# A change to a kernel

A Trainium2 kernel in raw Bass. Each change is traced through the code before it is run; then its result is given, and at the end why.

## The inputs

From the reference program:

~~~python
D_MODEL = 2048
BATCH = 1
SEQ = 256
DEPTH = 1
DEC_BATCH = 8
DEC_SEQ = 1
PAST_LEN = 2048
PAGE_SIZE = 128
CONV_W = 4
SSD_HEAD_DIM = 64
SSD_INNER = D_MODEL // 2
SSD_HEADS = SSD_INNER // SSD_HEAD_DIM
SSD_GROUPS = 2
SSD_HPG = SSD_HEADS // SSD_GROUPS
SSD_STATE = 128
SSD_CHUNK = 128
SSD_CONV_DIM = SSD_INNER + 2 * SSD_GROUPS * SSD_STATE
GDN_DK = 128
GDN_DV = 128
GDN_VDIM = D_MODEL // 2
GDN_HEADS = GDN_VDIM // GDN_DV
GDN_CHUNK = 64
GDN_CONV_DIM = GDN_HEADS * (2 * GDN_DK + GDN_DV)
D_MIX = SSD_INNER + GDN_VDIM
IN_SPLITS = (SSD_INNER, SSD_CONV_DIM, SSD_HEADS, GDN_CONV_DIM, GDN_HEADS, GDN_HEADS, GDN_VDIM)
IN_DIM = SSD_INNER + SSD_CONV_DIM + SSD_HEADS + GDN_CONV_DIM + 2 * GDN_HEADS + GDN_VDIM
PEER_HEADS = 8
PEER_NKEYS = 128
PEER_EXPERTS = PEER_NKEYS * PEER_NKEYS
PEER_DKEY = 256
PEER_TOPK = 16
PEER_BLOCK = 128
EPS = 1e-6
kernel_name = "hymba_ssd_gdn_peer_adaln_step"
~~~

The reference program's inputs, by name, type and shape:

~~~text
x_prompt: float32 [1, 256, 2048]
x_sample: float32 [8, 1, 2048]
c_prompt: float32 [1, 2048]
c_sample: float32 [8, 2048]
state_ssd: float32 [1, 8, 16, 64, 128]
state_ssd_conv: float32 [1, 8, 3, 1536]
state_gdn: float32 [1, 8, 8, 128, 128]
state_gdn_conv: float32 [1, 8, 3, 3072]
w_ada: float32 [1, 2048, 12288]
b_ada: float32 [1, 12288]
norm1_w: float32 [1, 2048]
norm2_w: float32 [1, 2048]
w_in: float32 [1, 2048, 6688]
ssd_conv_w: float32 [1, 4, 1536]
ssd_conv_b: float32 [1, 1536]
ssd_dt_bias: float32 [1, 16]
ssd_A_log: float32 [1, 16]
ssd_D: float32 [1, 16]
ssd_norm_w: float32 [1, 1024]
gdn_conv_w: float32 [1, 4, 3072]
gdn_dt_bias: float32 [1, 8]
gdn_A_log: float32 [1, 8]
gdn_norm_w: float32 [1, 128]
w_out: float32 [1, 2048, 2048]
peer_w_q: float32 [1, 2048, 2048]
peer_sub_keys: float32 [1, 8, 2, 128, 128]
peer_u: float32 [1, 16384, 2048]
peer_v: float32 [1, 16384, 2048]
final_norm_w: float32 [2048]
~~~

## The kernel

This version passes the check below. Parts that the changes do not touch are left out, as marked.

~~~python
from contextlib import ExitStack
import concourse.bass as bass
from concourse import mybir
ALU = mybir.AluOpType
ACT = mybir.ActivationFunctionType
F32 = mybir.dt.float32
F32R = mybir.dt.float32r
BF16 = mybir.dt.bfloat16
U32 = mybir.dt.uint32
SB = 56280
AX = mybir.AxisListType.X
P = 128
D = 2048
KT = D // P
TP, TS = 256, 8
T = TP + TS
# ... lines 17 to 19 left out
CT = 36
TQ, TK, TV, TX, TB, TC = 0, 8, 16, 24, 32, 34
# ... lines 22 to 32 left out
SLOTS = 4
N_ADA1, N_CONV, N_GATE, N_OUT, N_Q = 32, CT, 16, 16, 16
# ... lines 35 to 39 left out
T_OUT = T_ADA2 + N_ADA2
# ... lines 41 to 70 left out
class Steps:
    def __init__(self, eng, sem):
        self.eng, self.sem, self.base, self.k = eng, sem, 0, 0
    def mark(self, ins):
        ins.then_inc(self.sem, 1)
        self.k += 1
    def settle(self):
        self.eng.wait_ge(self.sem, self.base + self.k)
    def link(self, ins):
        self.mark(ins)
        self.settle()
# ... lines 82 to 87 left out
def build(nc, a, o):
    with ExitStack() as ctx:
        sem_of = {}
        def sem(name):
            name = REUSED[name][0] if name in REUSED else name
            if name not in sem_of:
                sem_of[name] = ctx.enter_context(nc.semaphore(name))
            return sem_of[name]
        def past(name):
            return REUSED[name][1]
        ps = ctx.enter_context(nc.psum_tensor("ps", [P, 8, 512], F32))
        left = [0]
        at = (nc.sbuf_base + 31) // 32 * 32
        placed = [0]
        def view(off, *dims, parts=P, of=F32):
            n = 1
            for d in dims:
                n *= d
            assert off + (n if of is not BF16 else n // 2) <= SB, (off, n)
            placed[0] += 1
            v = nc.alloc_sbuf_tensor_at(f"sb{placed[0]}", [parts, n], of, offset=at + 4 * off, align_bytes=8)[:, :]
            if len(dims) == 2:
                v = v.rearrange("p (a b) -> p a b", b=dims[1])
            elif len(dims) == 3:
                v = v.rearrange("p (a b c) -> p a b c", b=dims[1], c=dims[2])
            elif len(dims) == 4:
                v = v.rearrange("p (a b c d) -> p a b c d", b=dims[1], c=dims[2], d=dims[3])
            return v
        def take(*dims, parts=P):
            n = 1
            for d in dims:
                n *= d
            off = left[0]
            left[0] += n + (n % 2)
            return view(off, *dims, parts=parts)
# ... lines 123 to 143 left out
        ident, ones, tri = cst[:, 0:128], cst[:, 128:256], cst[:, 256:384]
# ... lines 145 to 163 left out
        xT_off = left[0]
        xT = take(KT, T)
        cv_off = left[0]
        cv = take(CT, T)
        zg_off = left[0]
        zg = take(16, T)
        br_off = left[0]
        BR = take(32, TP)
        tmp_off = left[0]
        hT_off = SLOTS * KT * P
        left[0] = tmp_off
        raw, cac = take(4, RAW), take(4, CV)
        cso, csi = take(CT, 9, 3), take(CT, 8, 3)
        left[0] = zg_off
# ... lines 178 to 181 left out
        left[0] = br_off
        whi, whi_f = take_r(2, KT, P)
        wlo, _ = take_r(2, KT, P)
        left[0] = tmp_off + 6700
# ... lines 186 to 195 left out
        spr, dAr = take(T, parts=32), take(T, parts=32)
        csr = take(TP, parts=32)
        hTl = view(hT_off, KT, T, of=F32R)
        mixl = view(left[0], KT, T, of=F32R)
        tail_off = left[0]
        SR = view(left[0], 32, 3, TS)
        adasb = view(SB - 560, 512)
        h1h, h1h_f = take_r(KT, T)
        mixh = view(zg_off, KT, T, of=F32R)
        mixh_f = mixh.bitcast(F32)
        assert left[0] <= SB, left[0]
        left[0] = hT_off
        xdt, xwf = take(2, 1024), take(2, 1024)
        left[0] = tmp_off
# ... lines 210 to 212 left out
        assert left[0] <= tmp_off + 6700
        hso = take(8, 128)
        assert left[0] <= tmp_off + 6700, left[0] - tmp_off
        left[0] = hT_off
        kf, vf, kb, Dm, LT, QK, Tm, Tt = (take(4, 128) for _ in range(8))
        left[0] = tmp_off
# ... lines 219 to 221 left out
        assert left[0] <= tmp_off + 6700
        left[0] = tail_off + 1280
        stm = take(8 * 128)
        BC = take(2, 4 * 128)
        Esel, XD, dtsel, ysm = take(8, TS), take(8, TS), take(8, TS), take(TS, 8)
        bcs = view(tail_off + 1280, 4 * 128, parts=8)
        assert left[0] <= SB
        left[0] = hT_off
        gst1 = take(32, 128)
        assert left[0] <= hT_off + KT * T
# ... lines 232 to 241 stand in the diff
        Aoh_off = left[0]
        Aoh = take(2, GT, 128)
        Boh_off = left[0]
        Boh = take(2, GT, 128)
        z = take(3, TP)
        xs1 = take(KT, TS)
# ... lines 248 to 250 left out
        left[0] = Aoh_off
# ... lines 252 to 258 left out
        hs = view(Boh_off, D, parts=TS)
        x1t = view(hT_off, 2, D)
        stage = view(xT_off, 128, TG)
        left[0] = cv_off
# ... lines 263 to 284 left out
        left[0] = sqb_off
# ... lines 286 to 293 left out
        left[0] = cand_off
# ... lines 295 to 300 left out
        left[0] = sk_off
# ... lines 302 to 305 left out
        craw = view(small_off, 4, TP)
        x2 = view(tmp_off, 2, D)
        junk = view(tmp_off + 2 * D, 2, 4, 512)
        ss, rstd = view(tmp_off + 4 * D, 2, 4), view(tmp_off + 4 * D + 8, 2)
# ... lines 310 to 313 left out
        gdn_s_in = a["state_gdn"].rearrange("b h k v -> k h b v")
# ... lines 315 to 317 left out
        def _(sp):
# ... lines 319 to 321 left out
            sp.dma_start(cT, a["condT"]).then_inc(sem("ld_cond"), 16)
            def tiles(src, free, n0, count, t0=0, first=0):
                with sp.Fori(first, count // SLOTS) as i:
                    for s in range(SLOTS):
                        sp.wait_ge(free, i * SLOTS + (n0 + s - SLOTS + 1))
                        sp.dma_start(wring[:, s, :, :], src[i * SLOTS + (t0 + s)]).then_inc(landed[s], 16)
            def four(src, free, n0, t0=0):
                for s in range(SLOTS):
                    sp.wait_ge(free, n0 + s - SLOTS + 1)
                    sp.dma_start(wring[:, s, :, :], src[t0 + s]).then_inc(landed[s], 16)
            for s in range(SLOTS):
                sp.dma_start(wring[:, s, :, :], a["w_ada"][s]).then_inc(landed[s], 16)
                if s == 0:
                    sp.dma_start(cst, a["consts"]).then_inc(sem("ld_const"), 16)
                    sp.dma_start(par, a["params"]).then_inc(sem("ld_par"), 16)
                if s == 1:
                    sp.dma_start(xT, a["xT"]).then_inc(sem("ld_x"), 16)
                if s == 2:
                    sp.dma_start(wsm, a["w_small"]).then_inc(sem("ld_wsm"), 16)
                    sp.dma_start(csi, a["conv_state"]).then_inc(sem("ld_csi"), 16)
            tiles(a["w_ada"], gemm_done, 0, N_FIRST, first=1)
# ... lines 343 to 350 stand in the diff
            def expert(n, src, at):
                sp.wait_ge(lo_ready, n - SLOTS + 1)
                sp.dma_start(wring[:, at % SLOTS, :, :].rearrange("p k n -> p (k n)"), src).then_inc(landed[at % SLOTS], 16)
            def operands(i, b):
                sp.dma_start(A[:, b].rearrange("p e t -> p (e t)"), a["a_dram"][i]).then_inc(sem(f"ld_act{b}"), 16)
                sp.dma_start(Gv[:, b].rearrange("p g e t -> p g (e t)"), a["g_dram"][i]).then_inc(sem(f"ld_gate{b}"), 16)
            for u in range(SLOTS):
                expert(L_E + u, a["peer_u"][u], u)
            for u in range(NE + 3):
# ... lines 360 to 364 left out
                if u >= 3:
                    e = u - 3
                    sp.wait_ge(sem("gelu_done"), e + 1 + past("gelu_done"))
                    sp.dma_start(a["a_dram"][e // 4, :, e % 4 * TP:(e % 4 + 1) * TP], z[:, e % 3, :]).then_inc(sem(f"act_stored{e % 3}"), 16)
                if u == S_ROWS + 5:
                    sp.wait_ge(sem("hs_ready"), 4)
                    sp.dma_start(a["hs_dram"], hs[0:TS]).then_inc(sem("hs_stored"), 16)
                g = GROUP_AT.get(u - 4)
                if g is not None and g % 4 == 3:
                    sp.wait_ge(sem("g_copied"), 2 * g + 2)
                    sp.dma_start(a["g_dram"][:, :, g // 4, :].rearrange("i p (e t) -> p i e t", t=TG), stage.rearrange("p (i e) t -> p i e t", e=4)
                                 ).then_inc(sem("g_stored"), 16)
                if u == S_NORM + 4:
                    sp.wait_ge(sem("ys_ready"), 1 + past("ys_ready"))
                    sp.dma_start(o["ys"], xs2).then_inc(sem("ys_stored"), 16)
                if u == NE - 6:
                    sp.wait_ge(sem("g_stored"), 16 * (TP // TG) + past("g_stored"))
                    sp.wait_ge(sem("comb_done"), TS + past("comb_done"))
                    for r, most in enumerate((48, 48, 32)):
                        sp.wait_ge(sem(f"act_stored{r}"), most + past(f"act_stored{r}"))
                    for i in range(2):
                        operands(i, i)
            for r in range(3):
                sp.wait_ge(sem(f"act_stored{r}"), 16 * ((NE + 2 - r) // 3) + past(f"act_stored{r}"))
# ... lines 389 to 391 left out
            def next_operands(i, j):
                sp.wait_ge(sem("coef_read"), i * 2 + j + past("coef_read"))
# ... lines 394 to 399 left out
            for tb in range(2):
                for half in range(2):
                    sp.wait_ge(sem("y_ready"), 2 * tb + half + 1 + past("y_ready"))
                    sp.dma_start(o["y_p"][tb * P:(tb + 1) * P, half * (D // 2):(half + 1) * (D // 2)],
                                 x2[:, tb, half * (D // 2):(half + 1) * (D // 2)]).then_inc(sem("y_stored"), 16)
            sp.wait_ge(sem("ys_stored"), 16 + past("ys_stored"))
            sp.wait_ge(sem("y_stored"), 64 + past("y_stored"))
        @block.tensor
        def _(pe):
# ... lines 409 to 412 left out
            def mm(out, l, r, start=True, stop=True):
                return pe.matmul(out, l, r, start=start, stop=stop)
            def tr(out, in_):
                return pe.transpose(out, in_, ident[0:in_.shape[0], 0:in_.shape[0]])
# ... lines 417 to 477 left out
            with pe.Fori(0, N_GATE // SLOTS) as i:
                for s in range(SLOTS):
# ... lines 480 to 483 left out
                    mm(ps[:, 4 + (s + 1) % 2, 0:T], ones, sqb[:, s, :]).then_inc(sem("sq_used"), 1)
# ... lines 485 to 550 left out
            for j in range(4):
                tr(ps[0:8, 0, j * 128:(j + 1) * 128], cv[:, TB + j, TP:T]).then_inc(sem("bc_ps"), 1)
# ... lines 553 to 561 left out
            with pe.Fori(0, 4) as i:
                pe.wait_ge(sem("kf_ready"), i * 2 + 2)
                pe.wait_ge(sem("kb_ready"), i + 1)
                pe.wait_ge(sem("gdn_free"), i + 1)
# ... lines 566 to 584 left out
                for l in range(1, LV):
# ... lines 586 to 594 left out
                    if l < LV - 1:
                        for p in range(4):
                            last = mm(ps[:, 4, p * 128:(p + 1) * 128], Tt[:, p, :], Xb[:, p, :])
                        last.then_inc(sem("tm_ps"), 1)
                    for p in range(4):
                        last = mm(ps[:, 1, p * 128:(p + 1) * 128], Xb[:, p, :], Tt[:, p, :])
# ... lines 601 to 605 left out
                for h in range(2):
                    last = mm(ps[:, 0, h * 128:(h + 1) * 128], Tt[:, 2 * h, :], Rv[:, 2 * h, :])
# ... lines 608 to 611 left out
                for h in range(2):
                    last = mm(ps[:, 1, h * 128:(h + 1) * 128], kd[:, 2 * h, :], VN[:, 2 * h, :])
                last.then_inc(sem("s_ps"), 1)
                for h in range(2):
                    mm(ps[:, 5, (2 * h) * 128:(2 * h + 1) * 128], VN[:, 2 * h, :], QK[:, 2 * h, :])
                pe.wait_ge(sem("s_ready"), i + 1)
                for h in range(2):
                    last = mm(ps[:, 0, 256 + h * 128:256 + (h + 1) * 128], kf[:, 2 * h + 1, :], S1[:, h, :])
                last.then_inc(sem("ks_ps"), 1)
                pe.wait_ge(sem("rv_ready"), i * 2 + 2)
                for h in range(2):
                    last = mm(ps[:, 0, h * 128:(h + 1) * 128], Tt[:, 2 * h + 1, :], Rv[:, 2 * h + 1, :])
                last.then_inc(sem("vn_ps"), 1)
                pe.wait_ge(sem("vn_ready"), i * 2 + 2)
                for h in range(2):
                    out = ps[:, 5, (2 * h + 1) * 128:(2 * h + 2) * 128]
                    mm(out, S1[:, h, :], qg[:, h, :], True, False)
                    last = mm(out, VN[:, 2 * h + 1, :], QK[:, 2 * h + 1, :], False, True)
                last.then_inc(sem("o_ps"), 1)
                for h in range(2):
                    last = mm(ps[:, 1, h * 128:(h + 1) * 128], kd[:, 2 * h + 1, :], VN[:, 2 * h + 1, :])
                last.then_inc(sem("s_ps"), 1)
            def ada_rest(g):
                for s in range(SLOTS):
                    pe.wait_ge(landed[s], 16 * (T_REST // SLOTS + g + 1))
# ... lines 637 to 656 stand in the diff
                if half:
                    ada_rest(2)
            pe.wait_ge(sem("mixl_ready"), 2)
            with pe.Fori(0, N_OUT // SLOTS) as i:
                for s in range(SLOTS):
                    pe.wait_ge(sem("x1_done"), i * SLOTS + s + 1)
                    tile(ps[:, s, 0:T], s % 2, i * SLOTS + (L_OUT + s), mixh, mixl)
            norm(KT)
            def scores(i, s):
                pe.wait_ge(sem("q_staged"), i * SLOTS + s + 1)
                pe.wait_ge(sem("score_used"), i * SLOTS + s + 1)
                for half in range(2):
                    last = mm(ps[:, 4 + s, half * P:(half + 1) * P],
                              qst[:, s, half * P:(half + 1) * P],
                              sk[:, bass.ds(i * SLOTS + s, 1), :].rearrange("p o t -> p (o t)"))
                last.then_inc(sem("score_ps"), 1)
            pe.sem_inc(sem("score_ps"), SLOTS)
# ... lines 674 to 676 left out
            with pe.Fori(0, N_Q // SLOTS) as i:
# ... lines 678 to 683 left out
            def u_tile(u):
# ... lines 685 to 691 left out
                for k in range(KT):
                    mm(both, whi[:, b, k, :], hU[:, k, :, 0:TP], k == 0, False)
# ... lines 694 to 758 left out
            def sample_norm():
                pe.wait_ge(sem("rsum_ready"), 1 + past("rsum_ready"))
                mm(ps[:, 6, 0:TS], ones, rsum).then_inc(sem("rn_ps"), 1)
# ... lines 762 to 833 left out
        def _(act):
# ... lines 835 to 857 left out
            act.sem_inc(sem("raw_ready"), 3 * SLOTS)
            act.sem_inc(sem("zg_ready"), SLOTS)
            act.sem_inc(sem("q_ready"), SLOTS)
            act.sem_inc(sem("cv_ready"), 8)
            act.sem_inc(sem("gdn_free"), 1)
# ... lines 863 to 865 left out
            def ada_first(first, last):
                with act.Fori(first, last) as i:
                    act.wait_ge(gemm_done, i * SLOTS + SLOTS)
                    act.copy(adasb, ps[:, 6, :]).then_inc(sem("ada_sb"), 1)
            ada_first(0, 4)
            act.wait_ge(sem("ld_const"), 16)
            act.wait_ge(sem("ld_x"), 16)
# ... lines 873 to 875 left out
            def high(slot, lands, done):
# ... lines 877 to 879 left out
                act.copy(whi[:, slot % 2], wring[:, slot]).then_inc(sem("hi_ready"), 1)
            def high_h(k, dst):
                for j in range(0, KT, 4):
                    act.wait_ge(sem("h_ready"), 4 * k + j // 4 + 1)
                    act.copy(dst[:, j:j + 4, :], hT[:, j:j + 4, :]).then_inc(sem("hth_ready"), 1)
# ... lines 885 to 889 left out
            act.copy(adasb, ps[:, 6, :]).then_inc(sem("ada_sb"), 1)
# ... lines 891 to 901 left out
            with act.Fori(0, N_CONV // SLOTS) as i:
                for s in range(SLOTS):
                    samp = raw[:, s, 3 + TP:RAW].rearrange("p (b w) -> p b w", w=4)
                    act.wait_ge(gemm_done, i * SLOTS + (T_CONV + s + 1))
                    act.copy(raw[:, s, 3:3 + TP], ps[:, s, 0:TP]).then_inc(sem("raw_ready"), 1)
                    act.copy(samp[:, :, 3], ps[:, s, TP:T]).then_inc(sem("raw_ready"), 1)
                    act.copy(samp[:, :, 0:3], csi[:, i * SLOTS + s, :, :]).then_inc(sem("raw_ready"), 1)
                    act.wait_ge(sem("raw_ready"), i * (3 * SLOTS) + 3 * (SLOTS + s + 1))
                    act.copy(cso[:, i * SLOTS + s, 0, :], raw[:, s, TP:TP + 3]).then_inc(sem("cso_ready"), 1)
                    act.copy(cso[:, i * SLOTS + s, 1:9, :], samp[:, :, 1:4]).then_inc(sem("cso_ready"), 1)
                    high_after(i, s, T_CONV)
                    act.wait_ge(sem("conv_done"), i * SLOTS + s + 1)
                    act.activation(cv[:, i * SLOTS + s, 0:TP], cac[:, s, 0:TP], ACT.Silu,
                                   bias=convb[:, bass.ds(i * SLOTS + s, 1)]).then_inc(sem("cv_ready"), 1)
                    act.activation(cv[:, i * SLOTS + s, TP:T],
                                   cac[:, s, 3 + TP:3 + TP + 29:4],
                                   ACT.Silu, bias=convb[:, bass.ds(i * SLOTS + s, 1)]).then_inc(sem("cv_ready"), 1)
            def gates(i, scale, bias, more=True):
                for s in range(SLOTS):
                    act.wait_ge(sem("sq_used"), i * SLOTS + (KT + s - 3))
                    act.activation(sqb[:, s, :], cv[:, i * SLOTS + s, :], ACT.Square).then_inc(sem("sq_ready"), 1)
# ... lines 923 to 947 left out
            act.copy(Bt.rearrange("p c n -> p (c n)"), ps[:, 7, :]).then_inc(sem("bt_ready"), 1)
            act.wait_ge(sem("m_sub"), 1)
            act.activation(Mb, Mb, ACT.Exp).then_inc(sem("m_exp"), 1)
            act.wait_ge(sem("h1_ps"), 1)
            act.copy(h1T.rearrange("p (g n) -> p g n", g=2), ps[:, 0:2, :]).then_inc(sem("h1_ready"), 1)
# ... lines 953 to 957 left out
            act.activation(Mb, Mb, ACT.Exp).then_inc(sem("m_exp"), 1)
            act.wait_ge(sem("m_used"), 1)
            act.activation(Mb, BR[:, 0:HS, CH:TP], ACT.Exp).then_inc(sem("m_exp"), 1)
# ... lines 961 to 964 left out
            act.copy(bcs[0:8], ps[0:8, 0, :]).then_inc(sem("bcs_ready"), 1)
            with act.Fori(0, 4) as i:
                act.wait_ge(sem("gdn_free"), i + 1)
                kt = cv[:, bass.ds(i * 2 + TK, 2), 0:TP]
                vt = cv[:, bass.ds(i * 2 + TV, 2), 0:TP]
                act.copy(kf.rearrange("p (h c) t -> p h (c t)", h=2), kt).then_inc(sem("kf_ready"), 1)
                act.copy(vf.rearrange("p (h c) t -> p h (c t)", h=2), vt).then_inc(sem("kf_ready"), 1)
                act.wait_ge(sem("dm_sub"), i + 1)
                act.activation(Dm, Dm, ACT.Exp).then_inc(sem("dm_exp"), 1)
                act.activation(qg, BR[:, bass.ds(i * 2 + 16, 2), CH:TP], ACT.Exp).then_inc(sem("qg_exp"), 1)
                def ada_copy(n):
# ... lines 976 to 978 left out
                    act.copy(adasb, ps[:, 6, :]).then_inc(sem("ada_sb"), 1)
                for l in range(1, LV):
# ... lines 981 to 983 left out
                    act.copy(Xb.rearrange("p a t -> p (a t)"), ps[:, 0, :]).then_inc(sem("x_ready"), 1)
# ... lines 985 to 988 left out
                act.copy(vn4[:, :, 0, :], ps[:, 0, 0:256].rearrange("p (h t) -> p h t", h=2)
                         ).then_inc(sem("vn_ready"), 1)
                ada_copy(3)
                act.wait_ge(sem("s_ps"), i * 2 + 1)
                act.copy(S1.rearrange("p h t -> p (h t)"), ps[:, 1, 0:256]).then_inc(sem("s_ready"), 1)
                act.wait_ge(sem("vn_ps"), i * 2 + 2)
                act.copy(vn4[:, :, 1, :], ps[:, 0, 0:256].rearrange("p (h t) -> p h t", h=2)
                         ).then_inc(sem("vn_ready"), 1)
            def ada_rest(g):
# ... lines 998 to 1011 stand in the diff
                if h % 4:
                    root(1.0 / P, epsc[:, 0:1])
                if h % 4 == 3:
                    root(1.0 / P, epsc[:, 0:1])
                if h == 7:
                    ada_rest(2)
            act.wait_ge(sem("mix_ready"), 1)
            act.copy(mixh[:, 0:8], cv[:, TX:TX + 8, :]).then_inc(sem("mixh_ready"), 1)
            act.wait_ge(sem("mix_ready"), 2)
            act.copy(mixh[:, 8:16], cv[:, TQ:TQ + 8, :]).then_inc(sem("mixh_ready"), 1)
            def high_next(i, s, t0):
# ... lines 1023 to 1031 stand in the diff
            act.wait_ge(sem("gst_stored"), 128)
            high_h(1, hU[:, :, 0, :])
            with act.Fori(0, N_Q // SLOTS) as i:
                for s in range(SLOTS):
                    high_next(i, s, T_Q)
                    act.wait_ge(gemm_done, i * SLOTS + (T_Q + s + 1))
                    act.wait_ge(sem("score_ps"), i * SLOTS + s + 1)
                    act.copy(qst[:, s, :], ps[:, s, 0:TP]).then_inc(sem("q_staged"), 1)
                    act.copy(qTs[:, bass.ds(i * SLOTS + s, 1), :], ps[:, s:s + 1, TP:T]).then_inc(sem("q_ready"), 1)
# ... lines 1041 to 1044 left out
            def finish(t):
                t0, n = TILES[t]
                act.wait_ge(sem("tk_ps"), t + 1)
                for j, v in enumerate((i1T, i2T, gT)):
                    act.copy(v[:, t0:t0 + n], ps[:, 7, j * 128:j * 128 + n]).then_inc(sem("tk_ready"), 1)
            def sample_rows(r):
                act.wait_ge(sem("hs_ps"), r + 1 + past("hs_ps"))
                act.copy(hs[:, r * 512:(r + 1) * 512], ps[0:TS, 6, :]).then_inc(sem("hs_ready"), 1)
            def x1_turn(r):
                act.wait_ge(sem("x1t_ps"), r + 1 + past("x1t_ps"))
                act.copy(x1t[:, r // 4, (r % 4) * 512:(r % 4 + 1) * 512], ps[:, 6, :]).then_inc(sem("x1t_ready"), 1)
            def gate_copy(g):
# ... lines 1057 to 1062 left out
                for h in range(2):
                    t0 = g % 4 * GT + 4 * h
                    act.copy(stage[:, :, t0:t0 + 4].rearrange("p a t -> p t a"),
                             ps[:, 2 + 2 * (g % 2) + h, :].rearrange("p (t a) -> p t a", t=4)).then_inc(sem("g_copied"), 1)
            def half(u):
# ... lines 1068 to 1070 left out
                act.copy(zh[:, u % 2, :], ps[:, u % 2, TP:2 * TP]).then_inc(sem("half_ready"), 1)
# ... lines 1072 to 1076 left out
            for u in range(NE):
# ... lines 1078 to 1097 left out
                if u == S_COMB + 15:
                    act.wait_ge(sem("comb_done"), TS + past("comb_done"))
                    act.copy(rows_s, ps[:, 6, :]).then_inc(sem("rows_s"), 1)
# ... lines 1101 to 1103 left out
                if S_WIDE < u <= S_WIDE + 8:
# ... lines 1105 to 1108 left out
                    act.copy(dst[:, i % 4 * 512:(i % 4 + 1) * 512], ps[:, 6 + i % 2, :]).then_inc(sem("wide_ready"), 1)
# ... lines 1110 to 1131 left out
        def _(dve):
# ... lines 1133 to 1136 left out
            def tt(out, x, y, op):
                return dve.tensor_tensor(out, x, y, op)
# ... lines 1139 to 1148 left out
            def over(v, n, at=1):
                return v.unsqueeze(at).broadcast_to(list(v.shape[:at]) + [n] + list(v.shape[at:]))
            dve.memset(sT[:, :, NC:32], 0.0).then_inc(sem("s_zero"), 1)
            dve.sem_inc(sem("x1_done"), SLOTS)
# ... lines 1153 to 1188 left out
            def low(n, slot):
                dve.wait_ge(sem("hi_ready"), n + 1)
                tt(wlo[:, slot % 2], wring[:, slot], whi_f[:, slot % 2], ALU.subtract).then_inc(sem("lo_ready"), 1)
            def low_h(k, high, to, j):
                dve.wait_ge(sem("hth_ready"), 4 * k + j // 4 + 1)
                tt(to[:, j:j + 4, :], hT[:, j:j + 4, :], high[:, j:j + 4, :], ALU.subtract).then_inc(sem("hl_ready"), 1)
# ... lines 1195 to 1201 left out
            def softplus(part):
# ... lines 1203 to 1215 left out
                else:
# ... lines 1217 to 1224 left out
                    dve.sem_inc(sem("dA_ready"), 1)
# ... lines 1226 to 1277 left out
            dve.sem_inc(sem("xdt_ready"), 1)
# ... lines 1279 to 1293 left out
            for c in range(2):
                dve.wait_ge(sem("m_exp"), c + 1)
# ... lines 1296 to 1310 left out
            dve.wait_ge(sem("m_exp"), 3)
# ... lines 1312 to 1329 left out
            dve.sem_inc(sem("xd_ready"), 1)
            dve.sem_inc(sem("ysm_ready"), 1)
            dve.wait_ge(sem("norm_free"), 17)
            with dve.Fori(0, 4) as i:
                st.enter(i, GDN_STEPS)
                def sample_sum(c):
                    dve.wait_ge(sem("stm_ready"), i * 2 + (c + 1))
# ... lines 1337 to 1339 left out
                dve.wait_ge(sem("gdn_free"), i + 1)
# ... lines 1341 to 1346 left out
                tt(kb.rearrange("p (h c) t -> p h (c t)", h=2), cv[:, bass.ds(i * 2 + TK, 2), 0:TP],
                   BR[:, bass.ds(i * 2 + 24, 2), :], ALU.mult).then_inc(sem("kb_ready"), 1)
# ... lines 1349 to 1355 left out
                dve.sem_inc(sem("lt_ready"), 1)
                tt(Tt, over(ident, 4), Bm0, ALU.subtract).then_inc(sem("t_ready"), 1)
# ... lines 1358 to 1369 left out
                for c in range(2):
                    last = tt(k4[:, :, c, :], kt4[:, :, c, :], over(Wt[:, c, bass.ds(i * 2 + 16, 2)], P, 2), ALU.mult)
                    st.mark(last)
                    last = tt(r4[:, :, c, :], v4[:, :, c, :], over(tok[:, 4 + c, bass.ds(i * 2 + 24, 2)], P, 2),
# ... lines 1374 to 1378 left out
                for l in range(1, LV):
                    if l < LV - 1:
                        dve.wait_ge(sem("tm_ps"), i * (LV - 2) + l)
                        tt(Tm, Tm, ps[:, 4, :].rearrange("p (a t) -> p a t", a=4), ALU.subtract
                           ).then_inc(sem("t_ready"), 1)
                    dve.wait_ge(sem("tt_ps"), i * (LV - 1) + l)
                    tt(Tt, Tt, ps[:, 1, :].rearrange("p (a t) -> p a t", a=4), ALU.subtract
# ... lines 1386 to 1391 left out
                for h in range(2):
                    last = stt(Rv[:, 2 * h + 1, :], ps[:, 0, 256 + h * 128:256 + (h + 1) * 128],
                               nbe[:, bass.ds(i * 2 + h, 1)], Rv[:, 2 * h + 1, :], ALU.mult, ALU.add)
                    if h == 0:
                        st.mark(last)
                last.then_inc(sem("rv_ready"), 1)
                dve.wait_ge(sem("o_ps"), i + 1)
                link(dve.tensor_copy(cv[:, bass.ds(i * 2 + TQ, 2), 0:TP],
# ... lines 1400 to 1402 left out
                st.mark(tt(mod[:, bass.ds(i * 12 + N_FIRST, 12), :],
                           ps[:, 7, 0:12 * NC].rearrange("p (n c) -> p n c", c=NC),
                           over(bada[:, bass.ds(i * 12 + N_FIRST, 12)], NC, 2), ALU.add))
                dve.wait_ge(sem("s_ps"), i * 2 + 2)
                dve.wait_ge(sem("s2_free"), i + 1)
                for h in range(2):
                    last = stt(S2[:, h, :], S1[:, h, :], LE1[:, bass.ds(i * 2 + (16 + h), 1)],
                               ps[:, 1, h * 128:(h + 1) * 128], ALU.mult, ALU.add)
                    if h == 0:
# ... lines 1412 to 1433 stand in the diff
                    t = 4 * g + j
                    v = cv[:, TX + t, :]
                    last = stt(v, v, ynw[:, t:t + 1], r, ALU.mult, ALU.mult)
                    if j < 3:
                        st.mark(last)
# ... lines 1439 to 1464 stand in the diff
                tt(mixl[:, 8 * j:8 * j + 8], cv[:, t:t + 8, :], mixh_f[:, 8 * j:8 * j + 8], ALU.subtract
                   ).then_inc(sem("mixl_ready"), 1)
            low(L_OUT, 0)
            dve.wait_ge(sem("ada_ps"), (N_FIRST + N_ADA2) // SLOTS)
# ... lines 1469 to 1474 stand in the diff
                    for s in range(SLOTS):
                        n = i * SLOTS + (8 * half + s)
                        low(i * SLOTS + (L_OUT + 8 * half + s + 1), (s + 1) % SLOTS)
                        dve.wait_ge(gemm_done, i * SLOTS + (T_OUT + 8 * half + s + 1))
                        st.mark(stt(xT[:, n, 0:TP], ps[:, s, 0:TP], mod[:, n + G1, 0:1], xT[:, n, 0:TP],
                                    ALU.mult, ALU.add))
                        link(tt(gtmp[:, s, :], ps[:, s, TP:T], mod[:, n + G1, 1:NC], ALU.mult))
# ... lines 1482 to 1487 stand in the diff
                                cv[:, i * 2 + (TK + 4 * half + s // 2), TP + (4 * s + p) % 8:TP + (4 * s + p) % 8 + 1],
                                pair, ALU.mult, ALU.add).then_inc(sem("gst_ready"), 1)
                st.leave(2)
            dve.wait_ge(sem("x1_done"), N_OUT + SLOTS)
            dve.wait_ge(sem("gst_stored"), 128)
            modulated(n2w, 48, 64, 1, lambda j: low_h(1, hU_f[:, :, 0, :], hU[:, :, 1, :], j))
            def top16(items, between=()):
                between = list(between)
                def stage(ops):
                    for it in items:
                        for op in ops:
                            st.mark(op(*it))
                    if between:
                        between.pop(0)()
                    st.settle()
# ... lines 1503 to 1507 left out
            def keys(j):
                dve.wait_ge(sem("score_ps"), j + 1 + SLOTS)
                top16([(ps[:, 4 + j % 4, half * P:(half + 1) * P], v[:, j, :], i[:, j, :],
                        work[:, (2 * (j % 4) + half) * P:(2 * (j % 4) + half + 1) * P])
                       for half, (v, i) in enumerate(((sv, siu), (sv_2, siu_2)))])
                dve.sem_inc(sem("score_used"), 1)
            dve.sem_inc(sem("score_used"), SLOTS)
# ... lines 1515 to 1521 left out
            def query_columns():
                dve.wait_ge(sem("q_ready"), N_Q + SLOTS)
                for j in range(16):
                    at = (j % 2) * 64 + (j // 2) * TS
                    st.mark(dve.tensor_copy(Qs[:, j, at:at + TS], qTs[:, j, :]))
                st.settle()
                dve.sem_inc(sem("qs_ready"), 1)
            def sample_top():
# ... lines 1530 to 1532 left out
                dve.sem_inc(sem("pair_ready"), 1)
# ... lines 1534 to 1539 left out
            def sample_decode():
# ... lines 1541 to 1543 left out
                dve.sem_inc(sem("cv_sub"), 1)
# ... lines 1545 to 1551 left out
            def sample_gate():
# ... lines 1553 to 1560 left out
                dve.sem_inc(sem("top_done"), 1)
            def sample_ids():
# ... lines 1563 to 1566 left out
                dve.sem_inc(sem("eid_ready"), 1)
            def prompt(t, values, indices):
# ... lines 1569 to 1595 left out
                dve.sem_inc(sem("cv_sub"), 1)
# ... lines 1597 to 1613 left out
                dve.sem_inc(sem("top_done"), 1)
# ... lines 1615 to 1629 left out
            def sample_coef():
# ... lines 1631 to 1633 left out
                dve.sem_inc(sem("coef_s"), 1)
# ... lines 1635 to 1657 left out
            def coefs(i, j, step):
# ... lines 1659 to 1669 left out
                else:
                    dve.wait_ge(sem("coef_hi"), i * 2 + (j + 1) + past("coef_hi"))
                    dve.wait_ge(sem("coef_read"), i * 2 + (j + 1) + past("coef_read"))
                    tt(cl[:, b], craw, ch_f[:, b], ALU.subtract).then_inc(sem("coef_ready"), 1)
            def retrieval():
# ... lines 1675 to 1696 left out
                for u in range(11, 25):
                    next(one)
                    if u == 14:
                        dve.tensor_copy(xs1, xT[:, :, TP:T]).then_inc(sem("xs_kept"), 1)
# ... lines 1701 to 1763 left out
            for tb in range(2):
# ... lines 1765 to 1774 left out
                dve.sem_inc(sem("ss_sum"), 1)
# ... lines 1776 to 1782 left out
        def _(pool):
            def tt(out, x, y, op):
                return pool.tensor_tensor(out, x, y, op)
            def over(v, n, at=1):
                return v.unsqueeze(at).broadcast_to(list(v.shape[:at]) + [n] + list(v.shape[at:]))
            pst = Steps(pool, sem("pool_steps"))
            pool.sem_inc(sem("s2_free"), 1)
# ... lines 1790 to 1818 left out
            with pool.Fori(0, 4) as i:
                pst.enter(i, 6)
                for c in range(2):
                    pool.dma_start(sst[:, c:c + 1].rearrange("p b (t n) -> p b t n", n=128),
                                   ssd_s_in[:, bass.ds(i * 2 + c, 1)]).then_inc(sem(f"ld_sst{c}"), 16)
# ... lines 1824 to 1832 left out
                def column(v, c):
                    return v[:, :, bass.ds(i * 2 + c, 1)].rearrange("p t o -> p (t o)")
# ... lines 1835 to 1838 left out
                for c in range(2):
# ... lines 1840 to 1853 left out
                    pool.sem_inc(sem("sst_new"), 1)
                    pool.dma_start(ssd_s_out[:, bass.ds(i * 2 + c, 1)],
                                   sst[:, c:c + 1].rearrange("p b (t n) -> p b t n", n=128)
                                   ).then_inc(sem(f"sst_stored{c}"), 16)
                    tt(g4(stm), g4(sst[:, c]), over(bt[:, 2:4, :], 4, 2), ALU.mult).then_inc(sem("stm_ready"), 1)
                    if c == 0:
                        level(4)
                pool.wait_ge(sem("gdn_free"), i + 2)
                pool.dma_start(gdn_p[:, bass.ds(i * 2, 2), :], S2).then_inc(sem("s2_stored"), 16)
                pool.wait_ge(sem("s2_stored"), i * 16 + 16)
                pool.sem_inc(sem("s2_free"), 1)
                pool.wait_ge(sem("stm_ready"), i * 2 + 2)
# ... lines 1866 to 1878 stand in the diff
            for j in range(4):
                if j:
                    pool.wait_ge(sem("gst_ready"), 16 * j)
                pool.dma_start(gvb, a["v_dram"][16 * j:16 * j + 16, :].partition_broadcast(P)
                               ).then_inc(sem("ld_gvb"), 16)
            for j in range(2):
                pool.wait_ge(sem("gst_ready"), 32 * j + 32)
                for h in range(4):
                    pool.dma_start(gdn_s_out[:, 4 * j + h], gst[j][:, 8 * h:8 * h + 8, :]
# ... lines 1888 to 1891 left out
            def gather(dst, table, b):
                return pool.indirect_dma_start(out=dst, out_offset=None, in_=table,
                                               in_offset=bass.IndirectOffsetOnAxis(ap=eid[:, b:b + 1], axis=0))
# ... lines 1895 to 1911 left out
def kernel(**inputs):
# ... lines 1913 to 1941 left out
    state = np.concatenate([x["state_gdn_conv"][0], x["state_ssd_conv"][0]], axis=2)
# ... lines 1943 to 1976 left out
~~~

## The check

Each version is built for the chip and then run in the instruction-level simulator with its race detector on. The run must end, and the outputs must be finite and agree with the reference within bounds. A version can fail by a data race, a semaphore race, a deadlock, NaN or inf, wrong values, a read of memory that it has not written, or a refusal by the build. The simulator fills memory that was never written with NaN and refuses most reads of bytes that still belong to an earlier tile. The race detector takes semaphore waits and drains, with what follows from them, as order. Queue order serves between TensorE's matmuls and transposes, except in the row-tile case below; on another engine it does not order a compute instruction's write after an earlier compute instruction's read, whatever the distance. It also counts as data races, when nothing orders them, two engines on one PSUM bank and 32-partition quadrant, reads included; two matmuls from different row tiles of one tiling mode into one bank and quadrant; and two Pool instructions in which different Q7 cores both read or both write the same 16 partitions, the cores being counted from each operand's start partition. A wait on an engine's compute instruction covers its earlier compute instructions. Most reads of SBUF or PSUM bytes last written under another tensor's name are refused, padding included.

## Change 1, to the kernel above

~~~diff
--- before.py
+++ after.py
@@ -232,10 +232,12 @@
         left[0] = tmp_off
         gst0 = take(32, 128)
         gst = (gst0, gst1)
-        kq, qkp = take(64, 2), take(64)
-        vn, ksm, vsm = take(64), take(64), take(64)
-        vrow = take(128, parts=64)
+        left[0] = tmp_off + 5888
+        qkp, vn, ksm, vsm = take(64), take(64), take(64), take(64)
+        vrow, skr, egk = take(128, parts=64), take(128), take(64)
         assert left[0] <= tmp_off + 6700
+        gsk = (view(br_off, 32, 128), view(xT_off, 32, 128))
+        kqz = view(br_off + 4096, 64, 32)
         gvb = view(cv_off + TV * T, 16, 128)
         left[0] = tmp_off
         hU, hU_f = take_r(KT, 2, T)
@@ -343,8 +345,24 @@
             four(a["w_in"], gemm_done, T_CONV)
             tiles(a["w_in"], lo_ready, 0, N_CONV + N_GATE, first=1)
             four(a["w_ada"], lo_ready, L_OUT, t0=N_FIRST)
+            for half in (1, 0):
+                if half == 0:
+                    sp.wait_ge(sem("m_exp"), 3)
+                for h in range(4):
+                    sp.dma_start(gsk[half][:, 8 * h:8 * h + 8, :], gdn_s_in[:, 4 * half + h]).then_inc(sem("ld_gsk"), 16)
             tiles(a["w_ada"], gemm_done, T_ADA2, N_ADA2, t0=N_FIRST, first=1)
             four(a["w_out"], gemm_done, T_OUT)
+            sp.wait_ge(sem("gdn_free"), 5)
+            sp.wait_ge(sem("s2_stored"), 64)
+            sp.wait_ge(sem("stm_ready"), TS)
+            for c in range(2):
+                sp.wait_ge(sem(f"sst_stored{c}"), 64)
+            sp.wait_ge(sem("skq_ps"), 1)
+            for half in range(2):
+                for h in range(4):
+                    sp.dma_start(gst[half][:, 8 * h:8 * h + 8, :], gdn_s_in[:, 4 * half + h]).then_inc(sem(f"ld_gst{half}"), 16)
+                if half == 0:
+                    sp.dma_start(xT, a["xT"]).then_inc(sem("ld_x"), 16)
             tiles(a["w_out"], lo_ready, L_OUT, N_OUT, first=1)
             tiles(a["w_q"], lo_ready, L_Q, N_Q)
             v_rows = a["peer_v"].rearrange("(a b) d -> b a d", b=P)
@@ -637,20 +655,24 @@
                     ada_part(s)
                 ada_turn((T_REST - T_ADA2 + N_FIRST) // SLOTS + g + 1, g * SLOTS * NC)
             pe.wait_ge(sem("gdn_free"), 5)
+            pe.wait_ge(sem("ld_gsk"), 128)
+            pe.wait_ge(sem("kq_ready"), 1)
+            for j in range(16):
+                for r in range(4):
+                    state = 16 * r + j
+                    last = pe.matmul(ps[32 * r:32 * r + 32, 2, 0:128], kqz[:, state, :], gsk[state // 32][:, state % 32, :],
+                                     start=j == 0, stop=j == 15, tile_position=(0, 32 * r))
+            last.then_inc(sem("skq_ps"), 1)
+            pe.wait_ge(sem("qkp_ready"), 1)
+            mm(ps[:, 1, 0:64], ones, qkp).then_inc(sem("qk_ps"), 1)
             ada_rest(0)
+            pe.wait_ge(sem("skr_ready"), 1)
+            tr(ps[:, 2, 128:256], skr).then_inc(sem("skq_ps"), 1)
             norm(4)
             norm(4)
-            pe.wait_ge(sem("qkp_ready"), 1)
-            mm(ps[:, 1, 0:64], ones, qkp).then_inc(sem("qk_ps"), 1)
-            pe.wait_ge(sem("kq_ready"), 1)
-            pe.wait_ge(sem("ld_gst"), 128)
-            for j in range(64):
-                if j == 32:
-                    ada_rest(1)
-                last = mm(ps[:, 2, 2 * j:2 * j + 2], gst[j // 32][:, j % 32, :], kq[:, j, :])
-            last.then_inc(sem("skq_ps"), 1)
             pe.wait_ge(sem("vns_ready"), 1)
             tr(ps[0:64, 3, 0:128], vn).then_inc(sem("vrow_ps"), 1)
+            ada_rest(1)
             for half in range(2):
                 for h in range(4):
                     norm(1)
@@ -998,14 +1020,16 @@
                 act.wait_ge(gemm_done, T_REST + SLOTS * (g + 1))
                 act.wait_ge(sem("ada_ps"), (T_REST - T_ADA2 + N_FIRST) // SLOTS + g)
                 act.copy(adasb, ps[:, 6, :]).then_inc(sem("ada_sb"), 1)
+            act.wait_ge(sem("skq_ps"), 1)
+            act.copy(skr, ps[:, 2, 0:128]).then_inc(sem("skr_ready"), 1)
             ada_rest(0)
             act.wait_ge(sem("ygate_ready"), 1)
             for g in range(2):
                 squares([cv[:, TX + 4 * g + j, :] for j in range(4)])
                 root(1.0 / 512, epsc[:, 0:1])
-            ada_rest(1)
             act.wait_ge(sem("vrow_ps"), 1)
             act.copy(vrow, ps[0:64, 3, 0:128]).then_inc(sem("vrow_ready"), 1)
+            ada_rest(1)
             act.wait_ge(sem("o_ready"), 1)
             for h in range(HG):
                 squares([cv[:, TQ + h, :]])
@@ -1023,9 +1047,14 @@
                 high((s + 1) % SLOTS, i * 16 + (t0 // SLOTS * 16 + 16 + 16 * ((s + 1) // SLOTS)),
                      i * SLOTS + (t0 + s))
             high(0, T_OUT // SLOTS * 16 + 16, None)
-            with act.Fori(0, N_OUT // SLOTS) as i:
-                for s in range(SLOTS):
-                    high_next(i, s, T_OUT)
+            for half in range(2):
+                with act.Fori(0, 2) as i:
+                    for s in range(SLOTS):
+                        high_next(i, s, T_OUT + 8 * half)
+                        act.wait_ge(sem(f"ld_gst{half}"), 64)
+                        for p in range(4):
+                            pair = gst[half][:, i * 16 + (4 * s + p), :]
+                            act.mul(pair, pair, egk[:, bass.ds(i * 16 + (32 * half + 4 * s + p), 1)]).then_inc(sem("gst_scaled"), 1)
             act.wait_ge(sem("x1_done"), N_OUT + SLOTS)
             squares([xT[:, k, :] for k in range(KT)])
             root(1.0 / D, epsc[:, 0:1])
@@ -1412,22 +1441,37 @@
                         st.mark(last)
                 last.then_inc(sem("gdn_free"), 1)
             st.leave(4)
+            qs, ks, vs = (cv[:, t:t + 8, TP:T] for t in (TQ, TK, TV))
+            eight = lambda v: v.rearrange("p (h b) -> p h b", b=TS)
+            link(dve.memset(kqz, 0.0))
+            slots = kqz.rearrange("p (r j) c -> p r (j c)", r=4)
+            for w, v in enumerate((ks, qs)):
+                st.mark(dve.tensor_copy(slots[:, :, w:w + 34 * 15 + 1:34].rearrange("p r (h b) -> p r h b", b=TS),
+                                        v.rearrange("p (r h) b -> p r h b", r=4)))
+            st.settle()
+            dve.sem_inc(sem("kq_ready"), 1)
+            link(tt(eight(qkp), qs, ks, ALU.mult))
+            dve.sem_inc(sem("qkp_ready"), 1)
             dve.wait_ge(sem("ysm_ready"), TS + 1)
             xs = cv[:, TX:TX + 8, TP:T]
             link(tt(xs, xs, over(dcol, TS, 2), ALU.mult))
             link(tt(xs, xs, ysm.rearrange("p b t -> p t b"), ALU.add))
             link(tt(cv[:, TX:TX + 8, :], cv[:, TX:TX + 8, :], zg[:, 0:8, :], ALU.mult))
             dve.sem_inc(sem("ygate_ready"), 1)
-            qs, ks, vs = (cv[:, t:t + 8, TP:T] for t in (TQ, TK, TV))
-            eight = lambda v: v.rearrange("p (h b) -> p h b", b=TS)
-            for c in range(2):
-                dve.wait_ge(sem(f"sst_stored{c}"), 64)
-            link(tt(eight(qkp), qs, ks, ALU.mult))
-            dve.sem_inc(sem("qkp_ready"), 1)
-            kq4 = kq.rearrange("p (h b) w -> p h b w", b=TS)
-            link(dve.tensor_copy(kq4[:, :, :, 0], ks))
-            link(dve.tensor_copy(kq4[:, :, :, 1], qs))
-            dve.sem_inc(sem("kq_ready"), 1)
+            dve.wait_ge(sem("skq_ps"), 2)
+            dve.wait_ge(sem("qk_ps"), 1)
+            skq = ps[:, 2, 128:256].rearrange("p (h b w) -> p h b w", b=TS, w=2)
+            eg = SR[:, 16:24, 0, :]
+            st.mark(dve.tensor_copy(eight(egk), eg))
+            be = SR[:, 24:32, 2, :]
+            link(tt(eight(vn), skq[:, :, :, 0], eg, ALU.mult))
+            link(tt(eight(vn), vs, eight(vn), ALU.subtract))
+            link(tt(eight(vn), eight(vn), be, ALU.mult))
+            dve.sem_inc(sem("vns_ready"), 1)
+            link(tt(eight(ksm), skq[:, :, :, 1], eg, ALU.mult))
+            link(tt(vsm, vn, ps[:, 1, 0:64], ALU.mult))
+            link(tt(qs, eight(ksm), eight(vsm), ALU.add))
+            dve.sem_inc(sem("o_ready"), 1)
             for g in range(2):
                 r = inv_root()
                 for j in range(4):
@@ -1439,26 +1483,12 @@
                 last.then_inc(sem("norm_free"), 1)
             dve.wait_ge(sem("norm_free"), norms[0])
             dve.sem_inc(sem("mix_ready"), 1)
-            dve.wait_ge(sem("skq_ps"), 1)
-            dve.wait_ge(sem("qk_ps"), 1)
-            skq = ps[:, 2, 0:128].rearrange("p (h b w) -> p h b w", b=TS, w=2)
-            eg = SR[:, 16:24, 0, :]
-            be = SR[:, 24:32, 2, :]
-            link(tt(eight(vn), skq[:, :, :, 0], eg, ALU.mult))
-            link(tt(eight(vn), vs, eight(vn), ALU.subtract))
-            link(tt(eight(vn), eight(vn), be, ALU.mult))
-            dve.sem_inc(sem("vns_ready"), 1)
-            link(tt(eight(ksm), skq[:, :, :, 1], eg, ALU.mult))
-            link(tt(vsm, vn, ps[:, 1, 0:64], ALU.mult))
-            link(tt(qs, eight(ksm), eight(vsm), ALU.add))
-            dve.sem_inc(sem("o_ready"), 1)
             for h in range(HG):
                 r = inv_root()
                 v = cv[:, TQ + h, :]
                 stt(v, v, onw[:, 0:1], r, ALU.mult, ALU.mult).then_inc(sem("norm_free"), 1)
             dve.wait_ge(sem("norm_free"), norms[0])
             tt(cv[:, TQ:TQ + 8, :], cv[:, TQ:TQ + 8, :], zg[:, 8:16, :], ALU.mult).then_inc(sem("mix_ready"), 1)
-            dve.wait_ge(sem("gst_scaled"), 2)
             dve.wait_ge(sem("ada_ps"), (N_FIRST + N_ADA2) // SLOTS)
             for j, t in enumerate((TX, TQ)):
                 dve.wait_ge(sem("mixh_ready"), j + 1)
@@ -1469,6 +1499,7 @@
             link(tt(mod[:, 84:96, :], ps[:, 7, 0:12 * NC].rearrange("p (n c) -> p n c", c=NC),
                     over(bada[:, 84:96], NC, 2), ALU.add))
             G1 = 32
+            dve.wait_ge(sem("ld_x"), 32)
             for half in range(2):
                 with dve.Fori(0, 2) as i:
                     st.enter(i, 2 * SLOTS)
@@ -1482,6 +1513,7 @@
                         tt(xT[:, n, TP:T], xT[:, n, TP:T], gtmp[:, s, :], ALU.add).then_inc(sem("x1_done"), 1)
                         if s == 0:
                             dve.wait_ge(sem("ld_gvb"), i * 16 + (32 * half + 16))
+                        dve.wait_ge(sem("gst_scaled"), i * 16 + (32 * half + 4 * s + 4))
                         for p in range(4):
                             pair = gst[half][:, i * 16 + (4 * s + p), :]
                             stt(pair, gvb[:, 4 * s + p, :],
@@ -1866,13 +1898,6 @@
                 for c in range(2):
                     pool.wait_ge(sem(f"sst_stored{c}"), i * 16 + 16)
             pst.leave(4)
-            for h in range(8):
-                pool.dma_start(gst[h // 4][:, 8 * (h % 4):8 * (h % 4) + 8, :], gdn_s_in[:, h]
-                               ).then_inc(sem("ld_gst"), 16)
-            pool.wait_ge(sem("skq_ps"), 1)
-            for j in range(2):
-                s4 = gst[j].rearrange("p (h b) v -> p h b v", b=TS)
-                tt(s4, s4, over(SR[:, 16 + 4 * j:20 + 4 * j, 0, :], 128, 3), ALU.mult).then_inc(sem("gst_scaled"), 1)
             pool.wait_ge(sem("vrow_ready"), 1)
             pool.dma_start(a["v_dram"], vrow[0:64]).then_inc(sem("v_out"), 16)
             pool.wait_ge(sem("v_out"), 16)
~~~

### Trace

**Step 1, inventory.**
- Layout: `kq` goes. `qkp, vn, ksm, vsm, vrow` move to `tmp_off + 5888`, joined by `skr` and `egk`. `gsk` views lie over BR and xT, and `kqz` over BR.
- SP: eight `ld_gsk` loads; later eight gst loads on `ld_gst0/1`; an xT reload on `ld_x`.
- PE: state products become 64 column-tiled matmuls into bank 2, then a transpose to `ps[:, 2, 128:256]`. The `qk_ps` product and `ada_rest` move.
- ACT: copies `skr`, reorders `ada_rest(1)`, and scales gst in the output loop.
- DVE: builds `kqz`, `qkp` and `egk`, moves the delta computation before the first norms, and drops the sst and `gst_scaled` gates.
- Pool: loses the gst loads and scaling.

**Step 2, space and aliases.** The small buffers take 4*64 + 128 + 128 + 64 = 576 words, so 5888 + 576 = 6464 <= 6700. `gsk[1]` uses 4096 of xT's 16*264 = 4224 words. `gsk[0]` covers 4096 words, BR heads 0..15. `kqz` takes 2048 words, BR heads 16..23; heads 24..31 stay clear. The layout lines for the GDN temporaries below 5888 are left out.

**Step 3, may SP overwrite xT this early?** Before `gsk[1]`, SP has passed `four(a["w_ada"], lo_ready, L_OUT, t0=N_FIRST)`, hence DVE's lows of the projection weights. Those need the finished gemms and follow the modulation that used xT. The next printed use of xT is the output loop. It is guarded by `dve.wait_ge(sem("ld_x"), 32)`, with xT reloaded whole under its own name after `skq_ps >= 1`. The second 16 cannot serve the first `ld_x >= 16` waits, which lie upstream of that reload.

**Step 4, BR.** `gsk[0]` waits for `m_exp >= 3`; the third increment is on the exponential that reads `BR[:, 0:HS, CH:TP]`. GDN reads heads 16 up. Some SSD lines after that point are left out. `kqz` is cleared after the GDN loop; ACT's reads into `qg` precede its `s_ready` work, on which PE's final `s_ps` depends, and DVE waits for that. DVE's own earlier reads are behind further settled steps. `whi/wlo` also live at `br_off`: ACT has waited on `skq_ps` before `high(0, ...)`, and DVE on `skq_ps >= 2` before `low(L_OUT, 0)`. Both follow PE's reads.

**Step 5, index algebra.** In group r, slot j, the selected column is w + 34j = 32j + (2j + w). For j=0 these are columns 0,1 of slot 0; for j=7, 14,15; for j=15, 30,31. The other columns are zero after the linked memset. State 16r+j therefore adds only to row 32r+2j+w, which is 2*state+w. Transposing `skr` gives the (h b w) order that DVE reads. The slice ends `w + 34*15 + 1` give 16 items each, and head pairs split as r=4, h=2, b=8.

**Step 6, are the tiled matmuls legal?** Stationary is [128,32], moving [128,128], output partitions 32r..32r+31, position (0,32r): the column tile matches the output start. Could four interleaved groups in bank 2 clear one another? The Trainium skill's PSUM page makes the cleared region bank × quadrant, and each r has its own quadrant. All tiles share row position 0 at full K, so no row-tile conflict arises. The fp32 transpose takes 128 partitions to 128 columns.

**Step 7, bank ownership.** ACT reads bank 2 after `skq_ps >= 1`; PE rewrites it only after `skr_ready`; DVE reads after `skq_ps >= 2`. Meanwhile PE's qk product is in bank 1, last read by DVE before `gdn_free` 5, and PE waits for that. `ada_rest` copies from bank 6 and turns into bank 7. vrow stays in bank 3. No pair meets.

**Step 8, waiting cycles in the middle.**
- DVE issues `kq_ready` and `qkp_ready` before anything from PE's new block.
- PE: products, qk, `ada_rest(0)`, wait `skr_ready`, transpose, two norms, wait `vns_ready`, vrow, `ada_rest(1)`.
- ACT: copy `skr`, `ada_rest(0)`, `ygate_ready`, two square/root groups, `vrow_ps`, `ada_rest(1)`, `o_ready`.
- DVE: ygate, wait `skq_ps` 2, vns, o, then two `inv_root`.

DVE's vns needs no norm, so a norm waiting on `norm_free` still gets it. The ada orders agree.

**Step 9, SP.** The m_exp wait occurs with four `w_ada` tiles already loaded, and the SSD work needs no later tile. `four(a["w_out"], gemm_done, T_OUT)` requires progress through `ada_rest(2)`, which depends on `gsk`, loaded already, not gst. The later gst loads wait on events all before the output gemm. No cycle.

**Step 10, gst reload.** gst0 covers GDN temporaries and gst1 covers `kf` onward. SP waits `gdn_free` 5 (1 + 4 increments), `s2_stored` 64, `stm_ready` 8, both `sst_stored` 64. These cover matrix reads and Pool's stores. Eight transfers, four per semaphore, make each wait of 64 complete.

**Step 11, removed waits.** DVE lost `sst_stored`; its small writes moved up to 5888, and SP took the wait for gst. Does `mixl` overwrite SR while Pool scales? Pool no longer reads SR there; its loop reads of `Esel`, `XD` and `BC` precede `stm_ready` and so the sample sums behind `ysm_ready` 9. `egk` is copied from SR and settled before `mixl`. gvb still follows `vrow_ready`, hence DVE's last read of `vs`.

**Step 12, output loops.** ACT increments `gst_scaled` four times per (half,i,s). First DVE wait: 4. At half 0, i=1, s=2: 16+12=28, and ACT has given 7*4=28. Last: 32+16+16=64. `high_next` with `T_OUT + 8*half` adds two ring turns for half 1, matching the former i=2,3. ACT does high before mul, and DVE low before the scaled wait, so neither blocks the other. egk index 32*half+16i+4s+p equals the state number. hU overwrites `egk` only after `gst_stored` 128, which follows all the muls.

**Step 13, hidden tables.** `REUSED` is left out. `ld_x` now totals 32, `skq_ps` 2 and `gst_scaled` 64, and three net semaphore names are new. If a later name reused one of them with an old offset, or the semaphore supply were nearly spent, this would break; no printed line shows either.

**Step 14, weighing.** No printed line yields a certain fault. The riskiest new access is loading `gsk[1]` over live-looking xT; the whole reload and `dve.wait_ge(sem("ld_x"), 32)` close it. Remaining doubt lies in the unseen reuse offsets and the extent of temporaries near 5888. The forecast is a pass.

Verdict before the run: it passes the check (chance of passing: 72 in 100).

### Result

The version passed the check. It also gave the right result on a Trainium2 chip.

## Why change 1 passed

A near version read memory that it had not written, or went out of bounds:

~~~text
RuntimeError: Attempt to read data for sbuf tensor sb41_89 (id: 46) accessed memory that's potentially conflicting with
  - sb40_88 (line 108, 
~~~

From that version to this one:

~~~diff
--- before.py
+++ after.py
@@ -235,5 +235,5 @@
         left[0] = tmp_off + 5888
         qkp, vn, ksm, vsm = take(64), take(64), take(64), take(64)
-        vrow, skr = take(128, parts=64), take(128)
+        vrow, skr, egk = take(128, parts=64), take(128), take(64)
         assert left[0] <= tmp_off + 6700
         gsk = (view(br_off, 32, 128), view(xT_off, 32, 128))
@@ -1055,7 +1055,5 @@
                         for p in range(4):
                             pair = gst[half][:, i * 16 + (4 * s + p), :]
-                            b = (4 * s + p) % 8
-                            act.mul(pair, pair, SR[:, bass.ds(i * 2 + (16 + 4 * half + s // 2), 1), 0, b:b + 1].rearrange("p o b -> p (o b)")
-                                    ).then_inc(sem("gst_scaled"), 1)
+                            act.mul(pair, pair, egk[:, bass.ds(i * 16 + (32 * half + 4 * s + p), 1)]).then_inc(sem("gst_scaled"), 1)
             act.wait_ge(sem("x1_done"), N_OUT + SLOTS)
             squares([xT[:, k, :] for k in range(KT)])
@@ -1465,4 +1463,5 @@
             skq = ps[:, 2, 128:256].rearrange("p (h b w) -> p h b w", b=TS, w=2)
             eg = SR[:, 16:24, 0, :]
+            st.mark(dve.tensor_copy(eight(egk), eg))
             be = SR[:, 24:32, 2, :]
             link(tt(eight(vn), skq[:, :, :, 0], eg, ALU.mult))
~~~

The easiest break is the decay factor that scales the old GDN state. `mixl = view(left[0], KT, T, of=F32R)` and `SR = view(left[0], 32, 3, TS)` begin at the same offset. The first `mixl` half takes 8*264 = 2112 words and so covers all 768 words of `SR`.

The change moves scaling from Pool, where DVE's `dve.wait_ge(sem("gst_scaled"), 2)` held `mixl` back, to ACT's output loop, after `mixl` is written. `st.mark(dve.tensor_copy(eight(egk), eg))` keeps it right: the next `link` settles the copy before `mix_ready`, and both come before the `mixl` subtractions. `egk` occupies words 6400 to 6463 past `tmp_off`, beyond `gst0`'s 4096. It is covered by `hU` only after `gst_stored` reaches 128, which follows every `act.mul`.

The near version has no `egk` and no copy into it, and reads `SR[...]` directly in that `act.mul`; nothing else differs. Its message refuses a read of `sb41_89` that conflicts with `sb40_88`. These are likely `SR` and `mixl`, two views made one after the other. The deciding rule is the checker's: most reads of bytes last written under another tensor's name are refused. On a chip that read would likely take `mixl` values as decay factors (not run).

The trace in hindsight. The forecast was right. Step 11 decided it: it asked about `mixl` over `SR` and closed it with "`egk` is copied from SR and settled before `mixl`". Step 12 added the `egk` index and its life until `hU`. Step 14 ranked `gsk[1]` over `xT` as the riskiest access, while the near version broke at `SR`. Steps 2, 3, 4, 9 and 13 leaned partly on left-out layout, modulation, SSD or `REUSED` lines. The pass settles, for the checker, the doubts about reuse offsets, semaphore supply and temporaries near 5888; the separate chip run gave the right result.

To carry over. When work that reads a small table is moved later and its old gate is removed, check which views share the table's bytes and whether one is written before the new read. If so, look for a settled copy in bytes that stay free until the last read.
